# A change to a kernel

A Trainium2 kernel in raw Bass. Each change is traced through the code before it is run; then its result is given, and at the end why.

## The inputs

From the reference program:

~~~python
D_MODEL = 1024
BATCH = 1
SEQ = 256
DEPTH = 2
DEC_BATCH = 1
DEC_SEQ = 1024
PAST_LEN = 512
GRID_W = 64
MLA_HEADS = 4
QK_NOPE = 128
QK_ROPE = 64
V_HEAD = 128
Q_RANK = 256
KV_RANK = 128
MLA_WIDTH = MLA_HEADS * V_HEAD
CONV_GROUPS = 4
CONV_WIDTH = 256
CONV_K = 3
CMLP_GROUPS = 4
CMLP_WIDTH = 256
CHUNK = 128
MIX_WIDTH = MLA_WIDTH + CONV_WIDTH + CMLP_WIDTH
IN_WIDTH = Q_RANK + KV_RANK + QK_ROPE + 3 * CONV_WIDTH + 2 * CMLP_WIDTH
N_EXPERTS = 16
EC_FACTOR = 2
EXPERT_FF = D_MODEL // 2
ROPE_BASE = 10000.0
EPS = 1e-6
Q_BLOCK = 128
kernel_name = "hybrid_mla_conv_gmlp_ec_diffusion_step"
_drawn_inputs = setup_inputs
def setup_inputs(seed: int = 0) -> dict:
    key = jax.random.key(seed)
    ks = jax.random.split(key, 26)
    f32 = jnp.float32
    def nrm(k, shape, scale):
        return jax.random.normal(k, shape, f32) * scale
    return {
        "x_prompt": nrm(ks[0], (BATCH, SEQ, D_MODEL), 1.0),
        "x_sample": nrm(ks[1], (DEC_BATCH, DEC_SEQ, D_MODEL), 1.0),
        "cache_ckv": nrm(ks[2], (DEC_BATCH, DEPTH, PAST_LEN, KV_RANK), 1.0),
        "cache_krope": nrm(ks[3], (DEC_BATCH, DEPTH, PAST_LEN, QK_ROPE), 1.0),
        "c": nrm(ks[4], (DEC_BATCH, D_MODEL), 1.0),
        "c_ctx": nrm(ks[5], (D_MODEL,), 1.0),
        "w_ada": nrm(ks[6], (DEPTH, D_MODEL, 6 * D_MODEL), 0.5 * D_MODEL ** -0.5),
        "b_ada": nrm(ks[7], (DEPTH, 6 * D_MODEL), 0.02),
        "norm1_g": 1.0 + nrm(ks[8], (DEPTH, D_MODEL), 0.05),
        "norm2_g": 1.0 + nrm(ks[9], (DEPTH, D_MODEL), 0.05),
        "w_in": nrm(ks[10], (DEPTH, D_MODEL, IN_WIDTH), D_MODEL ** -0.5),
        "q_norm_g": 1.0 + nrm(ks[11], (DEPTH, Q_RANK), 0.05),
        "kv_norm_g": 1.0 + nrm(ks[12], (DEPTH, KV_RANK), 0.05),
        "w_uq": nrm(ks[13], (DEPTH, Q_RANK, MLA_HEADS * (QK_NOPE + QK_ROPE)), Q_RANK ** -0.5),
        "w_ukv": nrm(ks[14], (DEPTH, KV_RANK, MLA_HEADS * (QK_NOPE + V_HEAD)), KV_RANK ** -0.5),
        "conv_w": nrm(ks[15], (DEPTH, CONV_K, CONV_WIDTH), CONV_K ** -0.5),
        "spatial_w": nrm(ks[16], (DEPTH, CMLP_GROUPS, CHUNK, CHUNK), CHUNK ** -0.5),
        "spatial_b": 1.0 + nrm(ks[17], (DEPTH, CMLP_GROUPS, CHUNK), 0.1),
        "w_out": nrm(ks[18], (DEPTH, MIX_WIDTH, D_MODEL), MIX_WIDTH ** -0.5),
        "w_router": nrm(ks[19], (DEPTH, D_MODEL, N_EXPERTS), D_MODEL ** -0.5),
        "w_gate": nrm(ks[20], (DEPTH, N_EXPERTS, D_MODEL, EXPERT_FF), D_MODEL ** -0.5),
        "w_up": nrm(ks[21], (DEPTH, N_EXPERTS, D_MODEL, EXPERT_FF), D_MODEL ** -0.5),
        "w_down": nrm(ks[22], (DEPTH, N_EXPERTS, EXPERT_FF, D_MODEL), EXPERT_FF ** -0.5),
        "final_norm_g": 1.0 + nrm(ks[23], (D_MODEL,), 0.05),
    }
def setup_inputs(seed=0):
    import zlib
    import numpy as np
    out = dict(_drawn_inputs(seed))
    spreads = {}
    factors = {'cache_ckv': 7.129, 'cache_krope': 8.0, 'norm2_g': 3.54, 'q_norm_g': 8.0}
    for name, (base, spread) in spreads.items():
        noise = np.random.default_rng([zlib.crc32(name.encode()), seed]).standard_normal(out[name].shape)
        drawn = base * np.exp(spread * noise) if base else spread * noise
        out[name] = __import__('jax').numpy.asarray(drawn.astype(out[name].dtype))
    for name, factor in factors.items():
        out[name] = (out[name] * factor).astype(out[name].dtype)
    return out
~~~

## The kernel

This version passes the check below. Parts that the changes do not touch are left out, as marked.

~~~python
from contextlib import ExitStack
import numpy as np
import concourse.bass as bass
from concourse import mybir
F32 = mybir.dt.float32
U32 = mybir.dt.uint32
ALU = mybir.AluOpType
ACT = mybir.ActivationFunctionType
AX = mybir.AxisListType.X
P = 128
DEPTH, D = 2, 1024
NP, NS, PAST = 256, 1024, 512
T = NP + NS
NT = T // P
PT = NP // P
KD = D // P
HEADS, NOPE, ROPE, VH = 4, 128, 64, 128
QR, KVR = 256, 128
E, FF = 16, 512
CAP_P, CAP_S = 2 * NP // E, 2 * NS // E
SLOTS = CAP_P + CAP_S
EPS = 1e-6
SCALE = float(NOPE + ROPE) ** -0.5
KEYS_S = PAST + NS
KEYS = NP + KEYS_S
CHUNKS = [(0, 512), (512, 512), (1024, 256)]
W_IN_UNITS = [(0, 448), (1216, 512), (704, 512), (448, 256)]
CONV_BLOCKS = [("gc0", 2, 0), ("xc0", 2, 256), ("gc1", 2, 128), ("xc1", 2, 384), ("gb0", 3, 0), ("gb1", 3, 128)]
NC = len(CONV_BLOCKS)
LANDED = {"in0": (0, 1), "in1": (1, 1), "in2": (2, 1), "in3": (0, 2), "up": (1, 6), "out0": (2, 2), "out1": (0, 3)}
SLOT_DMAS = [19, 22, 18]
PROMPT_TILES = None
ITEMS = []
# ... lines 34 to 36 left out
NI = len(ITEMS)
def parts_of(n):
    return 2 if ITEMS[n][1] is PROMPT_TILES else 3
def rounds_of(n):
    return 1 if ITEMS[n][1] is PROMPT_TILES else 3
ROUND_AT = [0]
for _n in range(NI):
    ROUND_AT.append(ROUND_AT[-1] + 2 * rounds_of(_n))
ROUNDS = ROUND_AT[-1]
UV_CHUNKS = [(1, 0), (1, 1), (0, 0), (0, 1), (2, 0), (2, 1), (0, 2), (0, 3), (1, 2), (1, 3), (2, 2), (2, 3)]
NU = len(UV_CHUNKS)
def turned(n, slot, r):
    return ROUND_AT[n] + slot * rounds_of(n) + r + 1
class Steps:
    def __init__(self, eng, sem):
        self.eng, self.sem, self.n = eng, sem, 0
    def done(self, ins):
        ins.then_inc(self.sem, 1)
        self.n += 1
        self.eng.wait_ge(self.sem, self.n)
def rope_tables():
    rows = NS // 64
    row = np.repeat(np.arange(rows), 64).astype(np.float32)
    col = np.tile(np.arange(64), rows).astype(np.float32)
    nf = ROPE // 4
    inv = np.power(np.float32(10000.0), -np.arange(nf, dtype=np.float32) / np.float32(nf)).astype(np.float32)
    ang = np.concatenate([row[:, None] * inv] * 2 + [col[:, None] * inv] * 2, axis=-1).astype(np.float32)
    sign = np.concatenate([-np.ones(nf), np.ones(nf)] * 2).astype(np.float32)
    return np.cos(ang).astype(np.float32), (np.sin(ang) * sign).astype(np.float32)
def backbone(nc, x_prompt, x_sample, cache_ckv, cache_krope, c, c_ctx, w_ada, b_ada, norm1_g, norm2_g, w_in,
             q_norm_g, kv_norm_g, w_uq, w_ukv, conv_w, spatial_w, spatial_b, w_out, w_router, w_gate, w_up,
             w_down, final_norm_g, rope_cos, rope_sin, rope_cos_t, rope_sin_t, y_prompt, y_sample, new_ckv, new_krope):
    x_dram = nc.dram_tensor("x_dram", (T, D), F32, kind="Internal").ap()
    xn_dram = nc.dram_tensor("xn_dram", (T, D), F32, kind="Internal").ap()
    mod_dram = nc.dram_tensor("mod_dram", (DEPTH, 2, 6 * D), F32, kind="Internal").ap()
    with ExitStack() as ctx:
        def sb(name, shape, dt=F32):
            return ctx.enter_context(nc.sbuf_tensor(name, shape, dt))
        def sem(name):
            return ctx.enter_context(nc.semaphore(name))
# ... lines 77 to 79 left out
        r2 = sb("r2", [P, 9216])
# ... lines 81 to 119 left out
        PS = ctx.enter_context(nc.psum_tensor("PS", [P, 8, 512], F32))
        def psum(bank, n, rows=P):
            return PS[0:rows, bank, 0:n]
        def psum_wide(bank, n, rows=P):
            return PS[0:rows, :, :].rearrange("p b n -> p (b n)")[:, bank * 512:bank * 512 + n]
        hT = r1[:, 0:KD * T].rearrange("p (k t) -> p k t", k=KD)
        QA = r1[:, 0:HEADS * T].rearrange("p (h t) -> p h t", h=HEADS)
        QP = r1[:, 5120:5120 + 2 * T].rearrange("p (h t) -> p h t", h=2)
        CKVT = r1[:, 7680:7680 + KEYS].rearrange("p (k c) -> p k c", c=KVR)
        g1 = r1[:, 0:2048].rearrange("p (g d) -> p g d", g=2)
# ... lines 130 to 134 left out
        CQ = lat[:, 0:2560].rearrange("p (k t) -> p k t", k=2)
        CKV = lat[:, 2560:2560 + KEYS]
        KR = lat[:, 4352:4352 + KEYS]
# ... lines 138 to 140 left out
        XT = [r2[:, D * i:D * (i + 1)] for i in range(4)]
        UV = r2[:, 0:5120].rearrange("p (t d) -> p t d", t=NT)
        U, VTOK = UV[:, :, 0:256], UV[:, :, 256:512]
        Y = [r2[:, 5120 + T * i:5120 + T * (i + 1)] for i in range(2)]
        CKVL = [r2[:, 5120 + KVR * i:5120 + KVR * (i + 1)] for i in range(2)]
        CKVP = r2[:, 5376:5632].rearrange("p (t d) -> p t d", t=PT)
        KPE = r2[:, 5632:6272].rearrange("p (t d) -> p t d", t=NT)
        KPER = r2[:, 6272:7296].rearrange("p (t d) -> p t d", t=NT - PT)
        KPES = mix[:, 3, 0:512].rearrange("p (t d) -> p t d", t=NT - PT)
        KPD = mix[:, 3, 512:768].rearrange("p (t d) -> p t d", t=PT)
        SPW = r2[:, 7680:8192].rearrange("p (g q) -> p g q", g=4)
        WST = r2[:, 8192:8704]
        CQT = [r2[:, 8704 + QR * i:8704 + QR * (i + 1)] for i in range(2)]
# ... lines 154 to 156 left out
        raw_ckv = mix[:, 1, 0:512].rearrange("p (t d) -> p t d", t=4)
        raw_kr = mix[:, 1, 512:1024].rearrange("p (t d) -> p t d", t=4)
        Pr = [r2[:, 1536 * i:1536 * (i + 1)] for i in range(2)]
        PTr = [r2[:, 1536 * (i + 2):1536 * (i + 3)].rearrange("p (k q) -> p k q", k=12) for i in range(2)]
        SHUF = r2[:, 6144:7168]
        OS = r2[:, 7168:7680].rearrange("p (s i c) -> p s i c", s=2, i=2)
        W_A = r2[:, 8192:9216].rearrange("p (h k c) -> p h k c", h=HEADS, k=2)
        XD = [r2[:, D * i:D * (i + 1)] for i in range(2)]
        XO = [r2[:, D * (2 + i):D * (3 + i)] for i in range(2)]
        junk_d = r2[:, 4096:5120]
        XN = [r2[:, D * (5 + i):D * (6 + i)] for i in range(2)]
        H2 = [r2[:, D * (7 + i):D * (8 + i)].rearrange("p (k t) -> p k t", k=KD) for i in range(2)]
        XS = r2[:, 0:D]
        XST = [r2[:, 2048 + 1280 * i:3328 + 1280 * i].rearrange("p (k s) -> p k s", k=KD) for i in range(2)]
        SG = r2[:, 4608:5248].rearrange("p (b s) -> p b s", b=4)
        HID = r2[:, 5248:5888].rearrange("p (b s) -> p b s", b=4)
        YES = r2[:, 6144:7168]
        YEP = r2[:, 7168:7424]
        mix_flat = mix[:, :, :].rearrange("p k t -> p (k t)")
        XSP = mix_flat[:, 0:KD * 544].rearrange("p (k s) -> p k s", k=KD)
        XQ = [mix_flat[:, 4352 + D * q:4352 + D * (q + 1)] for q in range(4)]
        W_IN = [ring[:, LANDED[f"in{u}"][0], 0:KD * w].rearrange("p (k n) -> p k n", k=KD)
                for u, (_, w) in enumerate(W_IN_UNITS)]
        W_UQN = ring[:, 1, 0:1024].rearrange("p (k n) -> p k n", k=2)
        W_UQR = ring[:, 1, 1024:1536].rearrange("p (k n) -> p k n", k=2)
        W_UKV = ring[:, 1, 1536:2560]
        W_T = ring[:, 1, 2560:4096]
        W_OUT = [ring[:, LANDED[f"out{n}"][0], :].rearrange("p (k n) -> p k n", k=KD) for n in range(2)]
        W_G = ring[:, 0, :].rearrange("p (k n) -> p k n", k=KD)
        W_U = ring[:, 1, :].rearrange("p (k n) -> p k n", k=KD)
        W_D = ring[:, 2, :].rearrange("p (k n) -> p k n", k=4)
# ... lines 188 to 194 left out
        ada_summed = sem("ada_summed")
        ada_copied = sem("ada_copied")
        ada_stored = sem("ada_stored")
# ... lines 198 to 201 left out
        xt_landed = [sem(f"xt_landed{i}") for i in range(4)]
        ss_ready = sem("ss_ready")
        xn_ready = sem("xn_ready")
        h_turned = sem("h_turned")
# ... lines 206 to 217 left out
        sp_landed = sem("sp_landed")
        sp_turned = sem("sp_turned")
        sp_ready = sem("sp_ready")
        cache_landed = sem("cache_landed")
# ... lines 222 to 246 left out
        p_turned = sem("p_turned")
# ... lines 248 to 255 left out
        xd_landed = [sem(f"xd_landed{i}") for i in range(2)]
        out_summed = sem("out_summed")
        xo_ready = sem("xo_ready")
        ss2_ready = sem("ss2_ready")
        xn2_ready = sem("xn2_ready")
        xo_stored = [sem(f"xo_stored{i}") for i in range(2)]
        xn_stored = [sem(f"xn_stored{i}") for i in range(2)]
# ... lines 263 to 277 left out
        xsp_copied = sem("xsp_copied")
# ... lines 279 to 283 left out
        xs_landed = sem("xs_landed")
        xs_turned = sem("xs_turned")
        xst_ready = sem("xst_ready")
        xst_ready2 = sem("xst_ready2")
# ... lines 288 to 294 left out
        ye_added = sem("ye_added")
# ... lines 296 to 299 left out
        fg_landed = sem("fg_landed")
        fx_landed = [sem(f"fx_landed{i}") for i in range(2)]
        fss_ready = sem("fss_ready")
        fy_ready = sem("fy_ready")
        fy_stored = [sem(f"fy_stored{i}") for i in range(2)]
        block = ctx.enter_context(nc.Block())
        def at(layer, per_layer, n):
            return layer * per_layer + n
        x_tiles = x_dram.rearrange("(t p) d -> t p d", p=P)
        xn_tiles = xn_dram.rearrange("(t p) d -> t p d", p=P)
# ... lines 310 to 320 left out
        def _(sp):
            for half in (slice(0, ROPE), slice(ROPE, P)):
                sp.dma_start(cos[half, :], rope_cos_t).then_inc(consts_landed, 16)
                sp.dma_start(sin[half, :], rope_sin_t).then_inc(consts_landed, 16)
            sp.dma_start(cos_tok[:, :, :], rope_cos.rearrange("(t p) d -> p t d", p=P)).then_inc(consts_landed, 16)
            sp.dma_start(sin_tok[:, :, :], rope_sin.rearrange("(t p) d -> p t d", p=P)).then_inc(consts_landed, 16)
            sp.dma_start(c_rows[0:8, :], c_ctx.rearrange("(k p) -> k p", p=P)).then_inc(c_landed, 16)
            sp.dma_start(c_rows[8:16, :], c.rearrange("b (k p) -> (b k) p", p=P)).then_inc(c_landed, 16)
            for n in range(12 * DEPTH):
                l, s = n // 12, n % 2
                if n >= 2:
                    sp.wait_ge(ada_summed, n - 1)
                sp.dma_start(ada_w[s], ada_src[l, n % 12]).then_inc(ada_landed[s], 16)
                sp.dma_start(ada_b[s], ada_bsrc[l, n % 12:n % 12 + 1, :]).then_inc(ada_landed[s], 16)
            def unit(slot, *pairs):
                for dst, src in pairs:
                    sp.dma_start(dst, src).then_inc(landed[slot], 16)
            for l in range(DEPTH):
                sp.wait_ge(gate_summed, l * E + 1)
                unit(0, (W_IN[0], w_in_src[l, :, :, 0:448]))
                sp.wait_ge(up_summed, l * E + 1)
                unit(1, (W_IN[1], w_in_src[l, :, :, 1216:1728]))
                sp.wait_ge(down_summed, l * E + 1)
                unit(2, (W_IN[2], w_in_src[l, :, :, 704:1216]))
                sp.wait_ge(lat_summed, at(l, NT, NT))
                unit(0, (W_IN[3], w_in_src[l, :, :, 448:704]))
                sp.wait_ge(uv_summed, at(l, NT, NT))
                for k in range(2):
                    unit(1, (W_UQN[:, k, :].rearrange("p (h n) -> p h n", h=HEADS), w_uq_src[l, :, k, :, 0:NOPE]),
                         (W_UQR[:, k, :].rearrange("p (h n) -> p h n", h=HEADS), w_uq_src[l, :, k, :, NOPE:NOPE + ROPE]))
                unit(1, (W_UKV, w_ukv[l]))
                sp.wait_ge(conv_summed, at(l, NC, 4))
                unit(2, (W_OUT[0], w_out_src[l, 0]))
                sp.wait_ge(conv_summed, at(l, NC, NC))
                unit(0, (W_OUT[1], w_out_src[l, 1]))
                sp.wait_ge(out_summed, at(l, NT, NT))
                with sp.Fori(0, E) as e:
                    sp.wait_ge(gate_summed, l * E + e + 1)
                    unit(0, (W_G, w_g_src[l, e]))
                    sp.wait_ge(up_summed, l * E + e + 1)
                    unit(1, (W_U, w_u_src[l, e]))
                    sp.wait_ge(down_summed, l * E + e + 1)
                    unit(2, (W_D, w_d_src[l, e]))
        @block.gpsimd
        def _(pool):
            pool.memset(ident[:, :], 0.0).then_inc(ident_zero, 1)
            pool.wait_ge(ident_zero, 1)
            pool.affine_select(out=ident[:, :], in_=ident[:, :], compare_op=ALU.not_equal, fill=1.0, base=0,
                               pattern=[[-1, P]], channel_multiplier=1).then_inc(ident_ready, 1)
            pool.memset(ones[:, :], 1.0).then_inc(ident_ready, 1)
            pool.memset(eps[:, :], EPS).then_inc(ident_ready, 1)
            pool.memset(idx_s[:, :], 0).then_inc(ident_ready, 1)
            pool.dma_start(x_dram[0:NP, :], x_prompt[0]).then_inc(ye_added, 16)
            pool.dma_start(x_dram[NP:T, :], x_sample[0]).then_inc(ye_added, 16)
            def stand_alone():
                pool.sem_inc(pool_waited, 1)
            for l in range(DEPTH):
                pool.wait_ge(ada_copied, 12 * (l + 1))
                pool.dma_start(mod_dram[l], ada_o).then_inc(ada_stored, 16)
            pool.wait_ge(ada_stored, 16 * DEPTH)
            for l in range(DEPTH):
                if l:
                    pool.wait_ge(vec_turned, 2 * l)
                for dst, src in ((mod_rows[:, :], mod_dram[l].rearrange("g (v p) -> (g v) p", p=P)),
                                 (vec_rows[0:8, :], norm1_g[l].rearrange("(k p) -> k p", p=P)),
                                 (vec_rows[8:16, :], norm2_g[l].rearrange("(k p) -> k p", p=P)),
                                 (vec_rows[16:18, :], q_norm_g[l].rearrange("(k p) -> k p", p=P)),
                                 (vec_rows[18:19, :], kv_norm_g[l].rearrange("(k p) -> k p", p=P)),
                                 (vec_rows[19:25, :], conv_w[l].rearrange("w (k p) -> (w k) p", p=P)),
                                 (vec_rows[25:29, :], spatial_b[l]),
                                 (gkv_all[:, l, :], kv_norm_g[l][None, :].to_broadcast([P, KVR])),
                                 (w_r_all[:, l, :, :], w_router[l].rearrange("(k p) e -> p k e", p=P))):
                    pool.dma_start(dst, src).then_inc(vec_landed, 16)
            for l in range(DEPTH):
                pool.wait_ge(ye_added, at(l, 32 * E, 32))
                for t in range(NT):
                    if t >= 4:
                        pool.wait_ge(h_turned, at(l, NT, t - 3))
                    pool.dma_start(XT[t % 4], x_tiles[t]).then_inc(xt_landed[t % 4], 16)
                    if t == 3:
                        for dst, src in ((raw_ckv, cache_ckv[0, l].rearrange("(t p) d -> p t d", p=P)),
                                         (raw_kr[:, :, 0:ROPE], cache_krope[0, l].rearrange("(t p) d -> p t d", p=P)),
                                         (raw_kr[:, :, ROPE:P], cache_krope[0, l].rearrange("(t p) d -> p t d", p=P))):
                            pool.dma_start(dst, src).then_inc(cache_landed, 16)
                        pool.dma_start(SPW, spatial_w[l].rearrange("g p q -> p g q")).then_inc(sp_landed, 16)
                pool.wait_ge(latnorm_ready, at(l, NT, PT))
                pool.dma_start(new_ckv[0, l].rearrange("(t p) d -> p t d", p=P), CKVP).then_inc(ctx_stored, 16)
                pool.dma_start(new_krope[0, l].rearrange("(t p) d -> p t d", p=P), KPE[:, 0:PT, :])\
                    .then_inc(ctx_stored, 16)
                pool.wait_ge(summed[1], at(l, NI, NI))
                for g in range(2):
                    pool.dma_start(g1[:, g, :], mod_dram[l, g:g + 1, 2 * D:3 * D].to_broadcast([P, D]))\
                        .then_inc(g_landed, 16)
                pool.dma_start(g2s, mod_dram[l, 1:2, 5 * D:6 * D].to_broadcast([P, D])).then_inc(g_landed, 16)
                for j in range(4):
                    pool.dma_start(g2p[32 * j:32 * j + 32, :],
                                   mod_dram[l, 0:1, 5 * D + 256 * j:5 * D + 256 * (j + 1)].to_broadcast([32, 256]))\
                        .then_inc(g_landed, 16)
                def load_xd(t):
                    if t >= 2:
                        pool.wait_ge(xo_ready, at(l, NT, t - 1))
                    pool.dma_start(XD[t % 2], x_tiles[t]).then_inc(xd_landed[t % 2], 16)
                pool.wait_ge(p_turned, at(l, ROUNDS, ROUNDS))
                load_xd(0)
                load_xd(1)
                for t in range(NT):
                    pool.wait_ge(xo_ready, at(l, NT, t + 1))
                    pool.dma_start(x_tiles[t], XO[t % 2]).then_inc(xo_stored[t % 2], 16)
                    if t + 2 < NT:
                        load_xd(t + 2)
                    pool.wait_ge(xn2_ready, at(l, NT, t + 1))
                    pool.dma_start(xn_tiles[t], XN[t % 2]).then_inc(xn_stored[t % 2], 16)
                for s in range(2):
                    pool.wait_ge(xn_stored[s], at(l, 16 * NT // 2, 16 * NT // 2))
                    pool.wait_ge(xo_stored[s], at(l, 16 * NT // 2, 16 * NT // 2))
                pool.wait_ge(ptab_ready, at(l, 1, 1))
                for q in range(4):
                    pool.indirect_dma_start(XQ[q], None, xn_dram, bass.IndirectOffsetOnAxis(idx_q[:, q:q + 1], 0))\
                        .then_inc(xq_landed[q], 16)
                def gather(e):
                    pool.tensor_copy(gcol[:, :], idx_s[:, bass.ds(e, 1)]).then_inc(gcol_ready, 1)
                    pool.wait_ge(gcol_ready, l * (E + 2) + e + 1)
                    stand_alone()
                    pool.indirect_dma_start(XS, None, xn_dram, bass.IndirectOffsetOnAxis(gcol[:, :], 0))\
                        .then_inc(xs_landed, 16)
                def add_prompt_slots(e, par):
                    pool.tensor_copy(XST[par][:, :, CAP_S:SLOTS], XSP[:, :, bass.ds(e * CAP_P, CAP_P)])\
                        .then_inc(xsp_copied, 1)
                pool.wait_ge(route_ready, at(l, 1, 1))
                gather(0)
# ... lines 451 to 454 left out
                with pool.Fori(0, E // 2) as ee:
                    for par in range(2):
# ... lines 457 to 460 left out
                        gather(e + 2)
                        pool.wait_ge(ye_added, l * (32 * E) + e * 32 + 32)
                        stand_alone()
                        pool.tensor_copy(scol[:, 0:1], idx_s[:, bass.ds(e, 1)])
# ... lines 465 to 468 left out
                        pool.indirect_dma_start(x_quarters, bass.IndirectOffsetOnAxis(scol[:, 1:2], 0), YEP, None,
                                                compute_op=ALU.add).then_inc(ye_added, 16)
                        pool.wait_ge(ys_ready, l * E + e + 2)
                        stand_alone()
                        pool.indirect_dma_start(x_dram, bass.IndirectOffsetOnAxis(scol[:, 0:1], 0), YES, None,
                                                compute_op=ALU.add).then_inc(ye_added, 16)
                pool.wait_ge(ye_added, l * (32 * E) + 32 * E + 32)
                pool.wait_ge(xs_landed, (l + 1) * 16 * (E + 2))
                pool.wait_ge(xst_ready, at(l, E + 1, E + 1))
                pool.wait_ge(xst_ready2, at(l, E + 1, E + 1))
                pool.wait_ge(xsp_copied, at(l, E + 1, E + 1))
            pool.dma_start(g1[:, 0, :], final_norm_g[None, :].to_broadcast([P, D])).then_inc(fg_landed, 16)
            for t in range(2):
                pool.dma_start(XD[t % 2], x_tiles[t]).then_inc(fx_landed[t % 2], 16)
            for t in range(NT):
                pool.wait_ge(fy_ready, t + 1)
                dst = y_prompt[0, t * P:(t + 1) * P, :] if t < PT else y_sample[0, (t - PT) * P:(t - PT + 1) * P, :]
                pool.dma_start(dst, XO[t % 2]).then_inc(fy_stored[t % 2], 16)
                if t + 2 < NT:
                    pool.dma_start(XD[t % 2], x_tiles[t + 2]).then_inc(fx_landed[t % 2], 16)
            for s in range(2):
                pool.wait_ge(fy_stored[s], 16 * NT // 2)
            pool.wait_ge(ctx_stored, 32 * DEPTH)
        @block.tensor
        def _(pe):
            for signal in (gate_summed, up_summed, down_summed):
                pe.sem_inc(signal, 1)
            pe.wait_ge(ident_ready, 4)
            pe.wait_ge(c_landed, 32)
            pe.transpose(psum(7, 16), c_rows[:, :], ident[0:16, 0:16]).then_inc(c_turned, 1)
            pe.wait_ge(c_ready, 1)
            for n in range(12 * DEPTH):
# ... lines 501 to 504 left out
                for k in range(KD):
                    pe.matmul(psum(s, 512, 2), c_t[:, k:16:KD], ada_w[s][:, k, :], start=(k == 0), stop=False)
                pe.matmul(psum(s, 512, 2), ones[0:1, 0:2], ada_b[s], start=False, stop=True).then_inc(ada_summed, 1)
            def unit_landed(l, name):
                slot, n = LANDED[name]
                pe.wait_ge(landed[slot], l * (16 * SLOT_DMAS[slot]) + 16 * n)
# ... lines 511 to 516 left out
            for l in range(DEPTH):
                w_r = w_r_all[:, l, :, :]
                def turn_x(t):
                    pe.wait_ge(xn_ready, at(l, NT, t + 1))
                    if t >= 2:
                        pe.wait_ge(h_ready, at(l, NT, t - 1))
                        pe.wait_ge(h_ready2, at(l, NT, t - 1))
                    for k in range(KD):
                        ins = pe.transpose(PS[:, 2 * (t % 2) + k // 4, (k % 4) * P:(k % 4 + 1) * P],
                                           XT[t % 4][:, k * P:(k + 1) * P], ident[:, :])
                    ins.then_inc(h_turned, 1)
                def turn_latents(t):
                    pe.wait_ge(latnorm_ready, at(l, NT, t + 1))
                    if t >= 2:
                        pe.wait_ge(lt_copied, at(l, NT, t - 1))
                    ckv = CKVP[:, t, :] if t < PT else CKVL[t % 2]
                    for k in range(2):
                        pe.transpose(PS[:, 6 + t % 2, k * P:(k + 1) * P], CQT[t % 2][:, k * P:(k + 1) * P], ident[:, :])
                    pe.transpose(PS[:, 6 + t % 2, 2 * P:3 * P], ckv, ident[:, :]).then_inc(lt_turned, 1)
                pe.wait_ge(vec_ready, DEPTH)
                turn_x(0)
                unit_landed(l, "in0")
# ... lines 539 to 552 left out
                for t in range(NT):
# ... lines 554 to 561 left out
                    if t == 1:
                        pe.wait_ge(sp_landed, at(l, 16, 16))
                        pe.wait_ge(lt_copied, at(l, NT, NT - 1))
                        for g in range(4):
                            ins = pe.transpose(PS[:, 6, g * P:(g + 1) * P], SPW[:, g, :], ident[:, :])
                        ins.then_inc(sp_turned, 1)
                    if t == 2:
                        pe.wait_ge(cache_landed, at(l, 48, 48))
                        pe.wait_ge(lt_copied, at(l, NT, NT))
                        for j in range(4):
# ... lines 572 to 632 left out
                def rotary_queries(p):
                    for j, (t0, tn) in enumerate(CHUNKS):
                        for k in range(2):
                            ins = pe.matmul(psum(3 + j, tn), W_UQR[:, k, P * p:P * (p + 1)], CQ[:, k, t0:t0 + tn],
                                            start=(k == 0), stop=(k == 1))
                    ins.then_inc(qp_summed, 1)
                def turn_ckv(r):
                    for j in range((8, 6)[r]):
                        k = 8 * r + j
                        ins = pe.transpose(PS[:, 6 + j // 4, (j % 4) * P:(j % 4 + 1) * P], CKV[:, k * P:(k + 1) * P],
                                           ident[:, :])
                    ins.then_inc(ct_turned, 1)
                def latent_queries(h):
                    base = 3 * (h % 2)
                    for j, (t0, tn) in enumerate(CHUNKS):
                        for k in range(2):
                            ins = pe.matmul(psum(base + j, tn), W_A[:, h, k, :], CQ[:, k, t0:t0 + tn], start=(k == 0),
                                            stop=(k == 1))
                    ins.then_inc(qa_summed, 1)
# ... lines 652 to 673 left out
                def queries_keys(n, c):
                    p, t = ITEMS[n]
                    if t is PROMPT_TILES:
                        return slice(c * P, (c + 1) * P), slice(0, NP), NP
                    return slice(t * P, (t + 1) * P), slice(NP + 512 * c, NP + 512 * (c + 1)), 512
                def scores(n, slot, c):
                    if n == NI or c >= parts_of(n):
                        return
                    q, keys, w = queries_keys(n, c)
                    ins = pe.matmul(psum(3 * slot + c, w), QA[:, 2 * ITEMS[n][0] + slot, q], CKV[:, keys],
                                    start=(slot == 0), stop=(slot == 1))
                    if slot == 1 and c == parts_of(n) - 1:
                        ins.then_inc(summed[1], 1)
                def rotary_scores(n, c):
                    if n == NI or c >= parts_of(n):
                        return
                    q, keys, w = queries_keys(n, c)
                    for slot in range(2):
                        rows = slice(ROPE * slot, ROPE * (slot + 1))
                        ins = pe.matmul(psum(3 * slot + c, w), QP[rows, ITEMS[n][0], q], KR[rows, keys],
                                        start=(slot == 1), stop=(slot == 0))
                    if c == parts_of(n) - 1:
                        ins.then_inc(summed[0], 1)
                def turn(n, slot, r):
# ... lines 698 to 701 left out
                    if k > 1:
                        pe.wait_ge(pt_ready, at(l, ROUNDS, k - 1))
                    if n and slot == 1 and r == 0:
                        pe.wait_ge(o_copied, at(l, NI, n))
                    for j in range(4):
                        ins = pe.transpose(PS[:, 6, j * P:(j + 1) * P], Pr[slot][:, (4 * r + j) * P:(4 * r + j + 1) * P],
                                           ident[:, :])
                    ins.then_inc(p_turned, 1)
                def times_values(n, slot, r):
                    if n < 0 or r >= rounds_of(n):
                        return
                    p, t = ITEMS[n]
                    pe.wait_ge(pt_ready, at(l, ROUNDS, turned(n, slot, r)))
                    if r == 0 and 2 * n + slot > 0:
                        pe.wait_ge(o_scaled, at(l, 2 * NI, 2 * n + slot))
# ... lines 717 to 726 left out
                def turn_out(n):
                    if n < 0:
                        return
                    tiles = PT if ITEMS[n][1] is PROMPT_TILES else 1
                    pe.wait_ge(o_scaled, at(l, 2 * NI, 2 * n + 2))
                    done = turned(n + 1, 1, 0) - 1 if n + 1 < NI else ROUNDS
                    pe.wait_ge(pt_ready, at(l, ROUNDS, done))
                    for slot in range(2):
                        for i in range(tiles):
                            c = (slot * tiles + i) * P
                            ins = pe.transpose(PS[:, 6, c:c + P], OS[:, slot, i, :], ident[:, :])
                    ins.then_inc(o_turned, 1)
                def value_heads(m):
                    c, h = UV_CHUNKS[m]
                    t0, tn = CHUNKS[c]
                    if m >= 6:
                        pe.wait_ge(uvh_copied[m % 2], at(l, NU // 2, m // 2 - 2))
                    pe.matmul(psum(m % 6, tn), W_UKV[:, h * 256 + NOPE:(h + 1) * 256], mix[:, h, t0:t0 + tn],
                              start=True, stop=True).then_inc(uvh_summed, 1)
# ... lines 746 to 809 left out
                for s in range(NT + 3):
                    if s < NT:
                        if s >= 2:
                            pe.wait_ge(xo_ready, at(l, NT, s - 1))
                        if s == 0:
                            for i in range(2):
                                pe.wait_ge(uvh_copied[i], at(l, NU // 2, NU // 2))
                        for n in range(2):
                            for k in range(KD):
                                ins = pe.matmul(psum(2 * (s % 2) + n, 512), mix[:, k, s * P:(s + 1) * P],
                                                W_OUT[n][:, k, :], start=(k == 0), stop=(k == KD - 1))
                        ins.then_inc(out_summed, 1)
                    t = s - 1
                    if 0 <= t < NT:
                        pe.wait_ge(xn2_ready, at(l, NT, t + 1))
                        if t >= 1:
                            pe.wait_ge(h2_ready, at(l, 2 * NT, 2 * t))
# ... lines 827 to 864 left out
                def turn_rows(n):
                    pe.wait_ge(xs_landed, l * (16 * (E + 2)) + n * 16 + 16)
                    for k in range(KD):
                        ins = pe.transpose(PS[:, 6 + k // 4, (k % 4) * P:(k % 4 + 1) * P], XS[:, k * P:(k + 1) * P],
                                           ident[:, :])
                    ins.then_inc(xs_turned, 1)
                turn_rows(0)
                with pe.Fori(0, E // 2) as ee:
                    for par in range(2):
                        e = ee * 2 + par
                        pe.wait_ge(xst_ready, l * (E + 1) + e + 1)
                        pe.wait_ge(xst_ready2, l * (E + 1) + e + 1)
                        pe.wait_ge(xsp_copied, l * (E + 1) + e + 1)
                        pe.wait_ge(yp_ready, l * E + e + 1)
                        pe.wait_ge(landed[0], l * (16 * SLOT_DMAS[0]) + e * 16 + 64)
# ... lines 880 to 910 left out
        def _(act):
            act.wait_ge(c_turned, 1)
            act.activation(c_t[:, :], psum(7, 16), ACT.Silu).then_inc(c_ready, 1)
            for n in range(12 * DEPTH):
                act.wait_ge(ada_summed, n + 1)
                if n == 12:
                    act.wait_ge(ada_stored, 16)
                act.activation(ada_o[:, 512 * (n % 12):512 * (n % 12 + 1)], psum(n % 2, 512, 2), ACT.Copy)\
                    .then_inc(ada_copied, 1)
            own = Steps(act, act_own)
            act.wait_ge(ident_ready, 4)
            for l in range(DEPTH):
                mod_t, vec_t = mod_all[:, l, :], vec_all[:, l, :]
                scale1, scale2 = scale1_all[:, l, :, :], scale2_all[:, l, :, :]
                def root_mean_square(dst, src, scratch, t):
                    own.done(act.activation(scratch, src, ACT.Square, accum_out=ss_act[:, t:t + 1]))
                    return act.activation(dst, ss_act[:, t:t + 1], ACT.Sqrt, bias=eps[:, :], scale=1.0 / D)
                def x_stats(t):
                    uses = (3, 3, 2, 2)[t % 4]
                    act.wait_ge(xt_landed[t % 4], at(l, 16 * uses, 16 * (t // 4 + 1)))
                    root_mean_square(ss[:, t:t + 1], XT[t % 4], junk, t).then_inc(ss_ready, 1)
                def modulate_x(t):
                    g = 0 if t < PT else 1
                    act.wait_ge(h_turned, at(l, NT, t + 1))
                    for k in range(KD // 2):
                        ins = act.activation(hT[:, k, t * P:(t + 1) * P], PS[:, 2 * (t % 2), k * P:(k + 1) * P],
                                             ACT.Identity, bias=mod_t[:, g * 48 + k:g * 48 + k + 1],
                                             scale=scale1[:, g, k:k + 1])
                    ins.then_inc(h_ready, 1)
                x_stats(0)
                x_stats(1)
                act.wait_ge(vec_ready, DEPTH)
                modulate_x(0)
                for t in range(NT):
# ... lines 945 to 981 left out
                def copy_rotary(p):
                    act.wait_ge(qp_summed, at(l, 2, p + 1))
                    act.activation(QP[:, p, :], psum_wide(3, T), ACT.Copy).then_inc(qp_copied, 1)
                def copy_ckv(r):
                    m = (1024, 768)[r]
                    act.wait_ge(ct_turned, at(l, 2, r + 1))
                    act.activation(CKVT.rearrange("p k c -> p (k c)")[:, 1024 * r:1024 * r + m], psum_wide(6, m),
                                   ACT.Copy).then_inc(ct_ready, 1)
# ... lines 990 to 996 left out
                def exponents(n, slot):
                    p, t = ITEMS[n]
                    act.wait_ge(max_ready, at(l, 2 * NI, 2 * n + slot + 1))
                    if n:
                        act.wait_ge(p_turned, at(l, ROUNDS, turned(n - 1, slot, rounds_of(n - 1) - 1)))
                        act.wait_ge(o_summed, at(l, 2 * NI, 2 * (n - 1) + slot + 1))
                    if t is PROMPT_TILES:
# ... lines 1004 to 1012 left out
                def copy_out(n):
                    if n < 0:
                        return
                    p, t = ITEMS[n]
                    tiles, t0 = (PT, 0) if t is PROMPT_TILES else (1, t)
                    act.wait_ge(o_turned, at(l, NI, n + 1))
                    act.activation(mix[:, 2 * p:2 * p + 2, t0 * P:(t0 + tiles) * P],
                                   psum(6, 2 * tiles * P).rearrange("p (h q) -> p h q", h=2), ACT.Copy)\
                        .then_inc(o_copied, 1)
                def copy_value_heads(m):
                    c, h = UV_CHUNKS[m]
                    t0, tn = CHUNKS[c]
                    act.wait_ge(uvh_summed, at(l, NU, m + 1))
                    act.activation(mix[:, h, t0:t0 + tn], psum(m % 6, tn), ACT.Copy)\
                        .then_inc(uvh_copied[0], 1)
# ... lines 1028 to 1037 left out
                for s in range(NT + 3):
                    if s < NT:
                        act.wait_ge(xo_ready, at(l, NT, s + 1))
                        root_mean_square(ss[:, s:s + 1], XO[s % 2], junk_d, s).then_inc(ss2_ready, 1)
                    t = s - 1
                    if 0 <= t < NT:
# ... lines 1044 to 1070 left out
                def modulate_rows(n, par):
                    act.wait_ge(xs_turned, l * (E + 1) + n + 1)
                    for k in range(KD // 2):
                        ins = act.activation(XST[par][:, k, 0:CAP_S], PS[:, 6, k * P:(k + 1) * P], ACT.Identity,
                                             bias=mod_t[:, 72 + k:73 + k], scale=scale2[:, 1, k:k + 1])
                    ins.then_inc(xst_ready, 1)
                modulate_rows(0, 0)
                with act.Fori(0, E // 2) as ee:
# ... lines 1079 to 1086 left out
            for t in range(NT):
                act.wait_ge(fx_landed[t % 2], 16 * (t // 2 + 1))
                own.done(act.activation(junk_d, XD[t % 2], ACT.Square, accum_out=ss_act[:, t:t + 1]))
                act.activation(ss[:, t:t + 1], ss_act[:, t:t + 1], ACT.Sqrt, bias=eps[:, :], scale=1.0 / D)\
# ... lines 1091 to 1098 left out
            def step(ins):
                own.done(ins)
# ... lines 1101 to 1116 left out
                def normalise_x(t):
                    dve.wait_ge(ss_ready, at(l, NT, t + 1))
                    step(dve.reciprocal(rstd[:, t:t + 1], ss[:, t:t + 1]))
                    dve.tensor_scalar(XT[t % 4], XT[t % 4], rstd[:, t:t + 1], None, ALU.mult).then_inc(xn_ready, 1)
                def modulate_x(t):
                    g = 0 if t < PT else 1
                    dve.wait_ge(h_turned, at(l, NT, t + 1))
                    for k in range(KD // 2, KD):
                        ins = dve.tensor_scalar(hT[:, k, t * P:(t + 1) * P], PS[:, 2 * (t % 2) + 1, (k - 4) * P:(k - 3) * P],
                                                scale1[:, g, k:k + 1], mod_t[:, g * 48 + k:g * 48 + k + 1], ALU.mult,
                                                ALU.add)
                    ins.then_inc(h_ready2, 1)
                def copy_latents(t):
                    dve.wait_ge(lt_turned, at(l, NT, t + 1))
                    c0 = t * P if t < PT else t * P + PAST
                    for k in range(2):
                        dve.tensor_scalar(CQ[:, k, t * P:(t + 1) * P], PS[:, 6 + t % 2, k * P:(k + 1) * P],
                                          vec_t[:, 16 + k:17 + k], None, ALU.mult)
                    dve.tensor_copy(CKV[:, c0:c0 + P], PS[:, 6 + t % 2, 2 * P:3 * P]).then_inc(lt_copied, 1)
# ... lines 1136 to 1167 left out
                def spatial(m):
                    g, half = m // 2, m % 2
                    dve.wait_ge(spat_summed, at(l, 8, m + 1))
                    u = U[:, 5 * half:5 * half + 5, 64 * g:64 * (g + 1)]
                    dve.scalar_tensor_tensor(out=u, in0=psum(6 + m % 2, 320).rearrange("p (t d) -> p t d", t=5),
                                             scalar=vec_t[:, 25 + g:26 + g], in1=u, op0=ALU.add, op1=ALU.mult)\
                        .then_inc(spat_used, 1)
# ... lines 1175 to 1201 left out
                def rotate(p):
                    x = QP[:, p, NP:T]
                    dve.wait_ge(qp_copied, at(l, 2, p + 1))
                    step(dve.stream_shuffle(SHUF, x, [(i + 16) % 32 for i in range(32)]))
                    step(dve.tensor_tensor(SHUF, SHUF, sin[:, :], ALU.mult))
                    step(dve.tensor_tensor(x, x, cos[:, :], ALU.mult))
                    dve.tensor_tensor(x, x, SHUF, ALU.add).then_inc(qp_ready, 1)
# ... lines 1209 to 1226 left out
                def copy_turned(n, slot, r):
                    if n < 0 or r >= rounds_of(n):
                        return
                    dve.wait_ge(p_turned, at(l, ROUNDS, turned(n, slot, r)))
                    if n:
                        dve.wait_ge(o_summed, at(l, 2 * NI, 2 * (n - 1) + slot + 1))
                    dve.tensor_copy(PTr[slot][:, 4 * r:4 * r + 4, :], psum(6, 512).rearrange("p (k q) -> p k q", q=P))\
                        .then_inc(pt_ready, 1)
                def invert_sum(n, slot):
                    if n < 0:
                        return
                    m, c = PT if ITEMS[n][1] is PROMPT_TILES else 1, 2 * slot
                    dve.wait_ge(exp_done, at(l, 2 * NI, 2 * n + slot + 1))
                    step(dve.reciprocal(pinv[:, c:c + m], psum_row[:, c:c + m]))
                def scale_out(n, slot):
                    if n < 0:
                        return
                    tiles = PT if ITEMS[n][1] is PROMPT_TILES else 1
                    c = 2 * slot
                    dve.wait_ge(o_summed, at(l, 2 * NI, 2 * n + slot + 1))
                    if n:
                        dve.wait_ge(o_turned, at(l, NI, n))
                    for i in range(tiles):
                        ins = dve.tensor_scalar(OS[:, slot, i, :], PS[:, 7, slot * 256 + i * P:slot * 256 + (i + 1) * P],
                                                pinv[:, c + i:c + i + 1], None, ALU.mult)
                    ins.then_inc(o_scaled, 1)
                def copy_value_heads(m):
                    c, h = UV_CHUNKS[m]
                    t0, tn = CHUNKS[c]
                    dve.wait_ge(uvh_summed, at(l, NU, m + 1))
                    dve.tensor_copy(mix[:, h, t0:t0 + tn], psum(m % 6, tn)).then_inc(uvh_copied[1], 1)
# ... lines 1258 to 1325 left out
                def top(a, slot):
                    step(dve.max(top_v[:, slot:slot + 8], a))
                    step(dve.max_index(top_i[:, slot:slot + 8], top_v[:, slot:slot + 8], a))
                    step(dve.match_replace(a, top_v[:, slot:slot + 8], a, -1.0))
# ... lines 1330 to 1345 left out
                def modulate_rows(n, par):
                    dve.wait_ge(xs_turned, l * (E + 1) + n + 1)
                    for k in range(KD // 2, KD):
                        ins = dve.tensor_scalar(XST[par][:, k, 0:CAP_S], PS[:, 7, (k - 4) * P:(k - 3) * P],
                                                scale2[:, 1, k:k + 1], mod_t[:, 72 + k:73 + k], ALU.mult, ALU.add)
                    ins.then_inc(xst_ready2, 1)
# ... lines 1352 to 1382 left out
_INS = ["x_prompt", "x_sample", "cache_ckv", "cache_krope", "c", "c_ctx", "w_ada", "b_ada", "norm1_g", "norm2_g",
        "w_in", "q_norm_g", "kv_norm_g", "w_uq", "w_ukv", "conv_w", "spatial_w", "spatial_b", "w_out", "w_router",
        "w_gate", "w_up", "w_down", "final_norm_g"]
_OUTS = [((1, NP, D), "float32"), ((1, NS, D), "float32"), ((1, DEPTH, NP, KVR), "float32"),
         ((1, DEPTH, NP, ROPE), "float32")]
def kernel(**inputs):
# ... lines 1389 to 1395 left out
    for name, a in held.items():
        a = np.ascontiguousarray(a)
        arrays[f"in_{name}_dram"] = a
        args.append(nc.dram_tensor(f"in_{name}_dram", a.shape, mybir.dt.from_np(a.dtype), kind="ExternalInput").ap())
    for i, (shape, dtype) in enumerate(_OUTS):
        args.append(nc.dram_tensor(f"out_{i}_dram", shape, mybir.dt.from_np(np.dtype(dtype)),
# ... lines 1402 to 1406 left out
~~~

## The check

Each version is built for the chip and then run in the instruction-level simulator with its race detector on. The run must end, and the outputs must be finite and agree with the reference within bounds. A version can fail by a data race, a semaphore race, a deadlock, NaN or inf, wrong values, a read of memory that it has not written, or a refusal by the build. The simulator fills memory that was never written with NaN and refuses most reads of bytes that still belong to an earlier tile. The race detector takes semaphore waits and drains, with what follows from them, as order. Queue order serves between TensorE's matmuls and transposes, except in the row-tile case below; on another engine it does not order a compute instruction's write after an earlier compute instruction's read, whatever the distance. It also counts as data races, when nothing orders them, two engines on one PSUM bank and 32-partition quadrant, reads included; two matmuls from different row tiles of one tiling mode into one bank and quadrant; and two Pool instructions in which different Q7 cores both read or both write the same 16 partitions, the cores being counted from each operand's start partition. A wait on an engine's compute instruction covers its earlier compute instructions. Most reads of SBUF or PSUM bytes last written under another tensor's name are refused, padding included.

## Change 1, to the kernel above

~~~diff
--- before.py
+++ after.py
@@ -332,6 +332,11 @@
                     sp.wait_ge(ada_summed, n - 1)
                 sp.dma_start(ada_w[s], ada_src[l, n % 12]).then_inc(ada_landed[s], 16)
                 sp.dma_start(ada_b[s], ada_bsrc[l, n % 12:n % 12 + 1, :]).then_inc(ada_landed[s], 16)
+            def rows_done(l):
+                sp.wait_ge(xs_landed, (l + 1) * 16 * (E + 2))
+                sp.wait_ge(xst_ready, at(l, E + 1, E + 1))
+                sp.wait_ge(xst_ready2, at(l, E + 1, E + 1))
+                sp.wait_ge(xsp_copied, at(l, E + 1, E + 1))
             def unit(slot, *pairs):
                 for dst, src in pairs:
                     sp.dma_start(dst, src).then_inc(landed[slot], 16)
@@ -342,6 +347,16 @@
                 unit(1, (W_IN[1], w_in_src[l, :, :, 1216:1728]))
                 sp.wait_ge(down_summed, l * E + 1)
                 unit(2, (W_IN[2], w_in_src[l, :, :, 704:1216]))
+                sp.wait_ge(ye_added, at(l, 32 * E, 32))
+                if l == 0:
+                    sp.wait_ge(ada_summed, 12 * DEPTH)
+                    sp.wait_ge(ada_stored, 16 * DEPTH)
+                else:
+                    rows_done(l - 1)
+                for t in range(NT):
+                    if t >= 4:
+                        sp.wait_ge(h_turned, at(l, NT, t - 3))
+                    sp.dma_start(XT[t % 4], x_tiles[t]).then_inc(xt_landed[t % 4], 16)
                 sp.wait_ge(lat_summed, at(l, NT, NT))
                 unit(0, (W_IN[3], w_in_src[l, :, :, 448:704]))
                 sp.wait_ge(uv_summed, at(l, NT, NT))
@@ -353,6 +368,22 @@
                 unit(2, (W_OUT[0], w_out_src[l, 0]))
                 sp.wait_ge(conv_summed, at(l, NC, NC))
                 unit(0, (W_OUT[1], w_out_src[l, 1]))
+                def load_xd(t):
+                    if t >= 2:
+                        sp.wait_ge(xo_ready, at(l, NT, t - 1))
+                    sp.dma_start(XD[t % 2], x_tiles[t]).then_inc(xd_landed[t % 2], 16)
+                sp.wait_ge(p_turned, at(l, ROUNDS, ROUNDS))
+                load_xd(0)
+                load_xd(1)
+                for t in range(NT):
+                    sp.wait_ge(xo_ready, at(l, NT, t + 1))
+                    sp.dma_start(x_tiles[t], XO[t % 2]).then_inc(xo_stored[t % 2], 16)
+                    if t + 2 < NT:
+                        load_xd(t + 2)
+                    if t == NT - 1:
+                        sp.wait_ge(out_summed, at(l, NT, NT))
+                    sp.wait_ge(xn2_ready, at(l, NT, t + 1))
+                    sp.dma_start(xn_tiles[t], XN[t % 2]).then_inc(xn_stored[t % 2], 16)
                 sp.wait_ge(out_summed, at(l, NT, NT))
                 with sp.Fori(0, E) as e:
                     sp.wait_ge(gate_summed, l * E + e + 1)
@@ -361,6 +392,19 @@
                     unit(1, (W_U, w_u_src[l, e]))
                     sp.wait_ge(down_summed, l * E + e + 1)
                     unit(2, (W_D, w_d_src[l, e]))
+            sp.wait_ge(ye_added, 32 * E * DEPTH + 32)
+            rows_done(DEPTH - 1)
+            sp.dma_start(g1[:, 0, :], final_norm_g[None, :].to_broadcast([P, D])).then_inc(fg_landed, 16)
+            for t in range(2):
+                sp.dma_start(XD[t % 2], x_tiles[t]).then_inc(fx_landed[t % 2], 16)
+            for t in range(NT):
+                sp.wait_ge(fy_ready, t + 1)
+                dst = y_prompt[0, t * P:(t + 1) * P, :] if t < PT else y_sample[0, (t - PT) * P:(t - PT + 1) * P, :]
+                sp.dma_start(dst, XO[t % 2]).then_inc(fy_stored[t % 2], 16)
+                if t + 2 < NT:
+                    sp.dma_start(XD[t % 2], x_tiles[t + 2]).then_inc(fx_landed[t % 2], 16)
+            for s in range(2):
+                sp.wait_ge(fy_stored[s], 16 * NT // 2)
         @block.gpsimd
         def _(pool):
             pool.memset(ident[:, :], 0.0).then_inc(ident_zero, 1)
@@ -393,16 +437,11 @@
                     pool.dma_start(dst, src).then_inc(vec_landed, 16)
             for l in range(DEPTH):
                 pool.wait_ge(ye_added, at(l, 32 * E, 32))
-                for t in range(NT):
-                    if t >= 4:
-                        pool.wait_ge(h_turned, at(l, NT, t - 3))
-                    pool.dma_start(XT[t % 4], x_tiles[t]).then_inc(xt_landed[t % 4], 16)
-                    if t == 3:
-                        for dst, src in ((raw_ckv, cache_ckv[0, l].rearrange("(t p) d -> p t d", p=P)),
-                                         (raw_kr[:, :, 0:ROPE], cache_krope[0, l].rearrange("(t p) d -> p t d", p=P)),
-                                         (raw_kr[:, :, ROPE:P], cache_krope[0, l].rearrange("(t p) d -> p t d", p=P))):
-                            pool.dma_start(dst, src).then_inc(cache_landed, 16)
-                        pool.dma_start(SPW, spatial_w[l].rearrange("g p q -> p g q")).then_inc(sp_landed, 16)
+                for dst, src in ((raw_ckv, cache_ckv[0, l].rearrange("(t p) d -> p t d", p=P)),
+                                 (raw_kr[:, :, 0:ROPE], cache_krope[0, l].rearrange("(t p) d -> p t d", p=P)),
+                                 (raw_kr[:, :, ROPE:P], cache_krope[0, l].rearrange("(t p) d -> p t d", p=P))):
+                    pool.dma_start(dst, src).then_inc(cache_landed, 16)
+                pool.dma_start(SPW, spatial_w[l].rearrange("g p q -> p g q")).then_inc(sp_landed, 16)
                 pool.wait_ge(latnorm_ready, at(l, NT, PT))
                 pool.dma_start(new_ckv[0, l].rearrange("(t p) d -> p t d", p=P), CKVP).then_inc(ctx_stored, 16)
                 pool.dma_start(new_krope[0, l].rearrange("(t p) d -> p t d", p=P), KPE[:, 0:PT, :])\
@@ -416,20 +455,6 @@
                     pool.dma_start(g2p[32 * j:32 * j + 32, :],
                                    mod_dram[l, 0:1, 5 * D + 256 * j:5 * D + 256 * (j + 1)].to_broadcast([32, 256]))\
                         .then_inc(g_landed, 16)
-                def load_xd(t):
-                    if t >= 2:
-                        pool.wait_ge(xo_ready, at(l, NT, t - 1))
-                    pool.dma_start(XD[t % 2], x_tiles[t]).then_inc(xd_landed[t % 2], 16)
-                pool.wait_ge(p_turned, at(l, ROUNDS, ROUNDS))
-                load_xd(0)
-                load_xd(1)
-                for t in range(NT):
-                    pool.wait_ge(xo_ready, at(l, NT, t + 1))
-                    pool.dma_start(x_tiles[t], XO[t % 2]).then_inc(xo_stored[t % 2], 16)
-                    if t + 2 < NT:
-                        load_xd(t + 2)
-                    pool.wait_ge(xn2_ready, at(l, NT, t + 1))
-                    pool.dma_start(xn_tiles[t], XN[t % 2]).then_inc(xn_stored[t % 2], 16)
                 for s in range(2):
                     pool.wait_ge(xn_stored[s], at(l, 16 * NT // 2, 16 * NT // 2))
                     pool.wait_ge(xo_stored[s], at(l, 16 * NT // 2, 16 * NT // 2))
@@ -477,17 +502,6 @@
                 pool.wait_ge(xst_ready, at(l, E + 1, E + 1))
                 pool.wait_ge(xst_ready2, at(l, E + 1, E + 1))
                 pool.wait_ge(xsp_copied, at(l, E + 1, E + 1))
-            pool.dma_start(g1[:, 0, :], final_norm_g[None, :].to_broadcast([P, D])).then_inc(fg_landed, 16)
-            for t in range(2):
-                pool.dma_start(XD[t % 2], x_tiles[t]).then_inc(fx_landed[t % 2], 16)
-            for t in range(NT):
-                pool.wait_ge(fy_ready, t + 1)
-                dst = y_prompt[0, t * P:(t + 1) * P, :] if t < PT else y_sample[0, (t - PT) * P:(t - PT + 1) * P, :]
-                pool.dma_start(dst, XO[t % 2]).then_inc(fy_stored[t % 2], 16)
-                if t + 2 < NT:
-                    pool.dma_start(XD[t % 2], x_tiles[t + 2]).then_inc(fx_landed[t % 2], 16)
-            for s in range(2):
-                pool.wait_ge(fy_stored[s], 16 * NT // 2)
             pool.wait_ge(ctx_stored, 32 * DEPTH)
         @block.tensor
         def _(pe):
~~~

### Trace

**Step 1. Hunks in order.**
- H1 adds `rows_done(l)` on the sync queue: waits on `xs_landed`, `xst_ready`, `xst_ready2`, `xsp_copied`.
- H2 moves the `XT` loads (r2 columns 0:4096, `xt_landed`) from Pool to sync, after the units in0 to in2, behind `ye_added`, the ada waits or `rows_done(l - 1)`.
- H3 moves the `XD` loads (r2 0:2048) and the `XO`/`XN` stores to sync, behind `p_turned`, `xo_ready`, `xn2_ready`, with one extra `out_summed` wait.
- H4 moves the final phase (`g1`, `XD`, `XO`, `fx_landed`, `fy_stored`) to the end of sync.
- H5 to H7 remove those blocks from Pool. The cache and `SPW` loads lose their `if t == 3`.

**Step 2. H1 counts.** Does `rows_done` ask for the right totals? With E = 16, `xs_landed` is waited to (l+1)\*16\*18, so 288 and 576. Pool waits for the same expression at the layer's end; gathers are numbered 0 to 17 (the loop runs `gather(e + 2)`; gather 1 lies in left-out lines). `xst_ready` is waited to 17, then 34. `modulate_rows` numbers its rows 0 to 16, and the waits `l * (E + 1) + e + 1` agree. Could a layer-1 increment help meet a layer-0 wait? Layer-1 gathers follow Pool's waits on `xn_stored` at 160, whose DMAs sync issues only after its `rows_done(0)`. The wait and the later increments are therefore ordered.

**Step 3. H2, layer 0.** Sync's `ye_added` value is 32, met only by Pool's two copies into `x_dram`, 16 each. Later increments are the expert scatters; these need expert weights that sync loads afterwards, so they are ordered too. The `ada_summed` wait is 24 and `ada_stored` is 32. The latter implies `ada_copied` 24, the order that Pool's old position supplied. Where `ada_w`, `ada_b` and `ada_o` lie is left out. Wherever they lie, their matrix reads and store have ended. The `mod_rows` and `vec_rows` loads were not waited for before `XT` on the old queue either, apart from `vec_turned` 2 before the second set. Their placement is in left-out lines, and nothing printed puts them in r2.

**Step 4. H2, loop by hand.** Loads t = 0 to 3 fill slots 0 to 3 without a further wait. At t = 4, `h_turned` ≥ 1 means that `XT[0]` has been transposed. That followed `xn_ready`, so the ACT square and the DVE scaling of the slot are over. At t = 9, `h_turned` ≥ 6 covers tile 5 in slot 1. Two DMAs on one `xt_landed` are never in flight together, because load t+4 follows the use of load t. This matters since the Trainium skill's DMA page warns that two DMAs in flight on one semaphore can fill each other's count.

**Step 5. H2, layer 1.** What used r2 0:4096 last? `XS` is 0:1024: the transpose of row set 16 precedes `xst_ready` 17, and the unread gather 17 is covered by `xs_landed` 288. `XST` spans 2048:4608. Its ACT, DVE and Pool writes are covered by the three row counts. Its expert reads by the gate and up matmuls are covered by `gate_summed` 17 and `up_summed` 17, which sync waits before units in0 and in1. In DRAM, `ye_added` is 32\*16 + 32 = 544, so every scatter-add has landed before `x_tiles[t]` is read.

**Step 6. Can H2 stall sync?** Sync now stands between in2 and in3 until `h_turned` reaches 6. That needs `xn_ready`, `h_ready` and unit in0, all supplied without later sync work; in1 and in2 are issued already. Unit in3 always waited for `lat_summed` NT, which itself needs all ten tiles. Pool's `sp_landed` and `cache_landed` loads come right after its `ye_added` wait. The chain moves forward in each layer.

**Step 7. Cache and SPW loads (H5).** They write `mix[:, 1]` and r2 7680:8192. Formerly they followed four unwaited issues, so no wait went with the removed lines before t = 4. In layer 1 the old `mix` user `XSP` is read by Pool copies, covered by `xsp_copied` 17. `XQ` starts at column 4352, clear of `mix[:, 1]`, which is 1280:2560 if a row is T wide. In r2, `H2[0]` (7168:8192) was read in routing, long before `ye_added` 544.

**Step 8. H3 loads.** `XD` covers r2 0:2048, over `Pr` (0:3072). `p_turned` at ROUNDS means that every transpose reading `Pr` has ended; ACT wrote `Pr` before that. `load_xd(2)` follows `xo_ready` 1, and the last, `load_xd(9)`, follows `xo_ready` 8 (tile 7 in slot 1). The load of `x_tiles[t]` lands before its store: `xo_ready` t+1 needs the loaded tile.

**Step 9. H3 stores and stall.** At t = 0 sync waits `xo_ready` 1, stores `XO[0]`, loads tile 2, waits `xn2_ready` 1, stores `XN[0]`. Tile 5 repeats with slot 1. At t = 9 there is no load; `out_summed` 10 is waited first, then `xn2_ready` 10. Does any of it need the expert weights queued behind? The out projection uses `W_OUT`, both units issued earlier; the gains come from Pool after `summed[1]`; the router weights come from Pool's early loads. `xn2_ready` therefore advances without the expert units, and no cycle appears. DVE's waits before reusing `XO` and `XN` lie in left-out lines, and their semaphores and counts are unchanged.

**Step 10. What Pool lost.** Waits on `p_turned`, `xo_ready` and `xn2_ready` are gone from Pool. Next it waits `xn_stored[s]` and `xo_stored[s]` to 80 (five stores of 16 per slot), then gathers into `XQ`, over `mix`. Is the out projection's read of `mix` still ordered before that? The last `XN` store is issued after sync's `out_summed` 10, and Pool waits for its landing. The same path orders `xn_dram` before the gathers and `XD` before `XS`, with `ptab_ready` and `route_ready` as before. Layer-1 `xn_dram` writes follow `rows_done(0)`; the `xq` gathers end before the `XSP` copies counted there, by way of left-out tensor lines.

**Step 11. H4.** `ye_added` is waited to 32\*16\*2 + 32 = 1056, equal to Pool's own last value. Then `rows_done(1)`. `g1[:, 0, :]` was last read for `xo`, finished by then. `XD` overlaps only `XS`, covered by 576. Load t+2 follows `fy_ready` t+1. Both `fy_stored` reach 80 and are waited. Pool ends on `ctx_stored` 64, which it still increments itself.

**Step 12. Legality.** All moved DMAs are fp32 to fp32 without cast or accumulate, which the DMA page allows from the sync queue; the accumulating scatters stay on Pool. Descriptor counts are far below the limit. Names `x_tiles`, `at` and the semaphores are defined above the block.

**Step 13. Weighing.** No printed line gives a fault. The riskiest new access is the layer-1 `XT` load over `XS` and `XST`; `rows_done(l - 1)` with `gate_summed` and `up_summed` closes it. The second is Pool's `XQ` gather after its lost waits, closed by `xn_stored` behind `out_summed`. What remains is doubt about buffers placed in left-out lines. The forecast is a pass.

Verdict before the run: it passes the check (chance of passing: 88 in 100).

### Result

The version passed the check. It also gave the right result on a Trainium2 chip.

## Why change 1 passed

A near version failed with a data race:

~~~text
RaceCondition: Single-core race (core 0)
WRITE(r2) without proper synchronization with prior op READ(r2) which is PE instruction #208, but this WRITE is only synchronized with PE instructions through #199. The current op is SDMA packets on HWDGE queue of SP (qSPDynamicHW) engines 0,1,2,3,4,5,6,7,8,9,10,11,12,13,14,15 (#59 on engine 0).
Prior Instruction I-1016 :  PE Matmult out=[dt.float32@PS_set:[[4096, 2], [1, 512]]] in=[dt.float32@r2_set:[[9216, 1], [1, 512]], dt.float32@ones_set:[[128, 1], [1, 2]]] start_tensor_calc=False stop_tensor_calc=True tile_size=(32, 32) tile_position=(0, 0)  update:S[ada_summed]++1
[cut]
~~~

From that version to this one:

~~~diff
--- before.py
+++ after.py
@@ -333,4 +333,9 @@
                 sp.dma_start(ada_w[s], ada_src[l, n % 12]).then_inc(ada_landed[s], 16)
                 sp.dma_start(ada_b[s], ada_bsrc[l, n % 12:n % 12 + 1, :]).then_inc(ada_landed[s], 16)
+            def rows_done(l):
+                sp.wait_ge(xs_landed, (l + 1) * 16 * (E + 2))
+                sp.wait_ge(xst_ready, at(l, E + 1, E + 1))
+                sp.wait_ge(xst_ready2, at(l, E + 1, E + 1))
+                sp.wait_ge(xsp_copied, at(l, E + 1, E + 1))
             def unit(slot, *pairs):
                 for dst, src in pairs:
@@ -344,4 +349,9 @@
                 unit(2, (W_IN[2], w_in_src[l, :, :, 704:1216]))
                 sp.wait_ge(ye_added, at(l, 32 * E, 32))
+                if l == 0:
+                    sp.wait_ge(ada_summed, 12 * DEPTH)
+                    sp.wait_ge(ada_stored, 16 * DEPTH)
+                else:
+                    rows_done(l - 1)
                 for t in range(NT):
                     if t >= 4:
@@ -384,4 +394,5 @@
                     unit(2, (W_D, w_d_src[l, e]))
             sp.wait_ge(ye_added, 32 * E * DEPTH + 32)
+            rows_done(DEPTH - 1)
             sp.dma_start(g1[:, 0, :], final_norm_g[None, :].to_broadcast([P, D])).then_inc(fg_landed, 16)
             for t in range(2):
~~~

The easiest break is layer 0: sync now loads `XT` itself, into r2 columns where the message shows the bias row of the ada matmul. In the kernel before, Pool loaded `XT` after `pool.wait_ge(ada_stored, 16 * DEPTH)`, which implied every ada matmul. That order does not follow the loads to another queue.

Sync's own ada loop ends with `sp.wait_ge(ada_summed, n - 1)` at n = 23, a wait for 22. Each n has eight matmuls over k and one bias matmul, nine in all. One transpose and 22 × 9 matmuls make 199, and nine more make 208, consistent with the message: ordered through #199, prior read #208, the bias matmul of n = 22. The writer is an SP DMA into r2, here the `XT` loads.

The version that passed adds `sp.wait_ge(ada_summed, 12 * DEPTH)`, which is 24, and `sp.wait_ge(ada_stored, 16 * DEPTH)`. The first covers the named read. The rule comes from the check: semaphore waits order accesses, and a wait on an engine's compute instruction covers its earlier compute instructions. The DMA page agrees that waits happen on the issuing sequencer. Whether `rows_done` was needed separately is not run.

The trace in hindsight. Step 3 decided it: "their matrix reads and store have ended" names the wait of 24 and what Pool's old position had supplied. Step 11 has false words: "`XD` overlaps only `XS`". Columns 0:2048 are also in `XT`, `UV` and `Pr`; `XS` is merely the overlapping tenant of the expert phase, so the finding stands. The other recounts hold: 288 and 576, 160, 544, 1056, and 80 per slot.

Step 13 ranked the layer-1 `XT` load first, whereas the near run broke in layer 0; the layer-1 hazard without `rows_done` is not run. Steps 3, 7, 9 and 10 leaned on left-out lines. The pass settles, for the check, the doubt about `ada_w` and `ada_b` placement, and the message shows the bias row in r2.

To carry over. When DMA loads move from one queue to another, list every wait the old queue had already passed, and compute what the new queue's own loop reaches at its last trip (here 22 of 24) before its first write to a reused buffer.
